# A change to a kernel

A Trainium2 kernel in raw Bass. Each change is traced through the code before it is run; then its result is given, and at the end why.

## The inputs

From the reference program:

~~~python
D_MODEL = 1024
BATCH = 1
SEQ = 256
DEPTH = 2
GRID_W = 64
CTX_LEN = 256
N_MIXERS = 2
NORM_EPS = 1e-6
DN_QK_HEADS = 8
DN_V_HEADS = 16
DN_HEAD_K = 128
DN_HEAD_V = 128
DN_KEY_DIM = DN_QK_HEADS * DN_HEAD_K
DN_VAL_DIM = DN_V_HEADS * DN_HEAD_V
DN_CONV_DIM = 2 * DN_KEY_DIM + DN_VAL_DIM
DN_CONV_K = 5
DN_CHUNK = 64
DN_IN_DIM = DN_CONV_DIM + DN_VAL_DIM + 4 * DN_V_HEADS
DT_MIN = 0.001
DT_MAX = 0.1
ATT_Q_HEADS = 8
ATT_KV_HEADS = 2
ATT_HEAD_DIM = 128
ATT_Q_DIM = ATT_Q_HEADS * ATT_HEAD_DIM
ATT_KV_DIM = ATT_KV_HEADS * ATT_HEAD_DIM
ATT_IN_DIM = ATT_Q_DIM + 2 * ATT_KV_DIM + ATT_Q_DIM
ATT_BLOCK = 128
ROPE_THETA = 10000.0
N_DN_LAYERS = (DEPTH + N_MIXERS - 1) // N_MIXERS
N_ATT_LAYERS = DEPTH // N_MIXERS
F32 = jnp.float32
DEPTH_2 = 1
SSM_INNER = D_MODEL
SSM_HEAD_DIM = 64
SSM_HEADS = SSM_INNER // SSM_HEAD_DIM
SSM_GROUPS = 2
SSM_STATE = 128
SSM_CONV = 5
SSM_CHUNK = 128
SSM_CONV_DIM = SSM_INNER + 2 * SSM_GROUPS * SSM_STATE
RWKV_DIM = D_MODEL // 2
def setup_inputs(seed=0):
    out = dict(first_inputs(seed))
    for name, value in second_inputs(seed + 1).items():
        if name != "x":
            out[name + "_2"] = value
    return out
def setup_inputs(seed=0):
    import zlib
    import numpy as np
    out = dict(_drawn_inputs(seed))
    spreads = {}
    factors = {'norm_g': 6.199,
     'dn_o_norm_g': 8.0,
     'att_q_norm_g': 8.0,
     'att_k_norm_g': 8.0,
     'ssm_conv_b_2': 3.872,
     'ssm_d_2': 25.423,
     'rwkv_w_up_2': 3.593,
     'rwkv_a0_2': 3.328,
     'rwkv_a_up_2': 5.298,
     'rwkv_k_k_2': 101.581,
     'rwkv_k_a_2': 2.794,
     'rwkv_ln_w_2': 4.522,
     'rwkv_ln_b_2': 22.853,
     'hgrn_norm_w_2': 3.966,
     'ssm_norm_w_2': 4.314,
     'norm2_w_2': 2.899}
    for name, (base, spread) in spreads.items():
        noise = np.random.default_rng([zlib.crc32(name.encode()), seed]).standard_normal(out[name].shape)
        drawn = base * np.exp(spread * noise) if base else spread * noise
        out[name] = __import__('jax').numpy.asarray(drawn.astype(out[name].dtype))
    for name, factor in factors.items():
        out[name] = (out[name] * factor).astype(out[name].dtype)
    return out
~~~

## The kernel

This version passes the check below. Parts that the changes do not touch are left out, as marked.

~~~python
import math
from contextlib import ExitStack, contextmanager
import numpy as np
import concourse.bass as bass
from concourse import mybir
F32 = mybir.dt.float32
ALU = mybir.AluOpType
ACT = mybir.ActivationFunctionType
AX = mybir.AxisListType
P = 128
D = 1024
KT = D // P
CTX = 256
SEQ = 256
TOK = CTX + SEQ
TT = TOK // P
CHUNK = 1024
SLOTS = 6
EPS = 1e-6
LEVELS = 7
QK_HEADS = 8
V_HEADS = 16
DN_GROUP = 6
ATT_Q = 8
ATT_KV = 2
# ... lines 26 to 82 left out
    return np.concatenate([np.asarray(m, np.float32) for m in tiles.values()], axis=1)
# ... lines 84 to 90 left out
    return np.concatenate([np.cos(ang), np.sin(ang)], axis=1).astype(np.float32)
# ... lines 92 to 99 left out
def inverse_root(nc, pool, C, x, ready, done, n=1):
    pool.wait_ge(ready, n)
# ... lines 102 to 106 left out
    return last
def spread(nc, C, out, cols, n):
    for i in range(n):
# ... lines 110 to 116 stand in the diff
        self.taken = 0
    def take(self):
        self.taken += 1
        first = self.FIRST + self.SIZE * self.turn
# ... lines 121 to 124 left out
def stage(nc, names):
    with ExitStack() as es:
        words = (names + " act_own dve_own pool_own").split()
        first = sets.take()
        assert len(words) <= Sets.SIZE
# ... lines 130 to 132 left out
        nc.sync.sem_clear(range(first, first + len(words)))
class Stream:
    def __init__(self, nc, w, sbuf, sems):
        self.nc, self.w, self.sbuf, self.sems = nc, w, sbuf, sems
        self.at, self.set, self.ready, self.cleared = 0, 0, 0, 0
    def slot(self, c):
        return self.sbuf[:, self.set, c, :]
    def loaded(self, c):
        return self.sems[self.set][c]
    def load(self, sp, which, c, index):
        src = self.w[bass.ds(index, 1)].rearrange("a p n -> p (a n)")
        sp.dma_start(self.sbuf[:, which, c, :], src).then_inc(self.sems[which][c], 16)
    def begin(self, per_body):
        sp = self.nc.sync
        for c in range(per_body, self.ready):
            sp.wait_ge(self.sems[self.set][c], 16)
        if per_body < self.ready:
            sp.sem_clear(self.some(self.set, per_body, self.ready))
# ... lines 151 to 154 left out
        self.ready = per_body
    def ahead(self, sp, n, offset):
        for c in range(n):
            self.load(sp, 1 - self.set, c, offset + self.at + n + c)
    def some(self, which, lo, hi):
        first = self.sems[which][lo].num
        assert self.sems[which][hi - 1].num == first + hi - 1 - lo
        return range(first, first + hi - lo)
    def turn(self, n):
        self.nc.sync.sem_clear(self.some(self.set, 0, n))
        self.set = 1 - self.set
        self.cleared = sets.taken
    def drain(self):
        for c in range(self.ready):
            self.nc.sync.wait_ge(self.sems[self.set][c], 16)
            self.nc.sync.sem_clear(self.sems[self.set][c])
# ... lines 171 to 182 left out
    def groups(self, count, per_group, s, block, visitors):
        first = self.set
        @block.sync
        def _(sp):
            def visit(g, h, r):
                other = (first + h + 1) % 2
                if not (isinstance(g, int) and g == 0):
                    sp.wait_ge(s["used"], g)
                if isinstance(g, int) and g == count - 1:
                    sp.sem_clear(self.some(other, 0, SLOTS))
# ... lines 193 to 195 left out
            sp.wait_ge(s["used"], count)
            sp.sem_clear(self.some((first + count - 1) % 2, 0, per_group))
        for decorate, run in visitors:
            decorate(run)
    def in_stage(self, count, per_group, summed, block, through=None, between={}):
        first = self.set
        through = through or [per_group * g for g in range(count + 1)]
        @block.sync
        def _(sp):
            for g in range(count):
                other = (first + g + 1) % 2
                if g:
                    sp.wait_ge(summed, through[g])
                if g == count - 1:
                    sp.sem_clear(self.some(other, 0, SLOTS))
# ... lines 211 to 214 left out
            sp.wait_ge(summed, through[count])
            sp.sem_clear(self.some((first + count - 1) % 2, 0, per_group))
    def wait(self, pe, h, r, c):
        pe.wait_ge(self.sems[(self.set + h) % 2][c], r * 16 + 16)
    def chunk(self, h, c):
        return self.sbuf[:, (self.set + h) % 2, c, :]
    def passed(self, count, per_group):
        self.set = (self.set + count) % 2
        self.at += count * per_group
class Beside:
    def __init__(self, nc, st, src, dst, per_body, places, s, n, half_tanh=False):
        self.nc, self.st, self.src, self.dst, self.per_body, self.places, self.s, self.n = nc, st, src, dst, per_body, places, s, n
        self.how = {"func": ACT.Tanh, "scale": 0.5} if half_tanh else {"func": ACT.Copy}
        self.summed = self.copied = self.part = 0
    def sum_tile(self, pe):
# ... lines 230 to 232 left out
        pe.wait_ge(self.st.loaded(c), 16)
        if c >= len(self.places):
            pe.wait_ge(self.s["x_out"], c + 1 - len(self.places))
        accumulate(self.nc, self.places[c % len(self.places)], [self.st.slot(c)[:, P * k:P * k + P] for k in range(KT)],
                   [self.src(k) for k in range(KT)]).then_inc(self.s["x_summed"], 1)
        self.summed += 1
    def products(self, pe, count):
        for at in range(self.part, self.part + count):
            c, k = at // KT, at % KT
            place = self.places[c % len(self.places)]
            if k == 0:
                pe.wait_ge(self.st.loaded(c), 16)
                if c >= len(self.places):
                    pe.wait_ge(self.s["x_out"], c + 1 - len(self.places))
# ... lines 247 to 258 left out
class BesideGroups(Beside):
    per_group = 1
    def products(self, pe, count):
        for at in range(self.part, self.part + count):
# ... lines 263 to 265 left out
            if k == 0:
                self.st.wait(pe, g % 2, g // 2, slot)
                if c >= len(self.places):
                    pe.wait_ge(self.s["x_out"], c + 1 - len(self.places))
# ... lines 270 to 289 left out
def linear(nc, st, bank, count, per_body, src, n_tok, evacuate, k_tiles=KT):
    held = k_tiles if k_tiles < 8 else -(-k_tiles // 8) * 8
    tiles = per_body * 8 // held
    banks = min(8, 2 * tiles)
# ... lines 294 to 298 left out
    with stage(nc, "used summed evacuated") as (s, block):
        def tensor(pe):
            def visit(g, h, r):
                for m in range(tiles):
                    q = h * tiles + m
                    if not (isinstance(g, int) and g * tiles + m < before(q)):
                        pe.wait_ge(s["evacuated"], g * tiles + (m + 1 - before(q)))
                    for k in range(k_tiles):
                        c, b = (m * held + k) // 8, (m * held + k) % 8
                        if b == 0 or k == 0:
                            st.wait(pe, h, r, c)
                        mm = nc.tensor.matmul(bank[q % banks][:, 0:n_tok], st.chunk(h, c)[:, P * b:P * b + P], src(k),
                                              start=(k == 0), stop=(k == k_tiles - 1))
                    mm.then_inc(s["summed"] if m < tiles - 1 else s["used"], 1)
            walk(pe, count, visit)
        def vector(dve):
            def visit(g, h, r):
                for m in range(tiles):
                    if m == tiles - 1:
                        dve.wait_ge(s["used"], g + 1)
                    else:
                        dve.wait_ge(s["summed"], g * (tiles - 1) + (m + 1))
                    evacuate(g * tiles + m, bank[(h * tiles + m) % banks]).then_inc(s["evacuated"], 1)
            walk(dve, count, visit)
# ... lines 323 to 328 stand in the diff
def opening(nc, st, bank, C, h, h_loaded, begin_loads, c_cols, g_cols, bias, mod, u, sc, o_source, o_scale, silu_c, pick, row_sums, row_turn,
            make_front, front_names, buffers, load_held):
    gated, v_t, k_t, state, rn, raw, inv_t, short, eye, lower, half, hc, hs, conv_cols = buffers
    count = 4
    streams = ((0, CTX, 1), (CTX, SEQ, 0))
    sq = gated[:, 0:KT, :]
# ... lines 335 to 354 left out
    with stage(nc, names + front_names) as (s, block):
        front = make_front(s)
        @block.sync
        def _(sp):
            for g in range(count - 1):
                if g:
                    sp.wait_ge(s["used"], 4 * g)
                for c in range(4):
                    st.load(sp, (first + g + 1) % 2, c, st.at + 4 * (g + 1) + c)
            for n in range(2):
                which = (first + n) % 2
                sp.wait_ge(s["used"], 4 * (count - 1 + n))
                if n:
                    sp.sem_clear(st.some(which, 0, SLOTS))
# ... lines 369 to 382 left out
        def _(pe):
            def group(g):
                for p in range(4):
                    st.wait(pe, g % 2, g // 2, p)
# ... lines 387 to 389 left out
                mm.then_inc(s["used"], 4)
# ... lines 391 to 439 left out
        def _(act):
# ... lines 441 to 445 left out
            for g in range(count):
                act.wait_ge(s["used"], 4 * g + 4)
# ... lines 448 to 568 left out
    nc.sync.sem_clear(h_loaded)
    st.at += 4 * count
    st.ready = DN_GROUP
    st.turn(DN_GROUP)
    st.at += DN_GROUP
# ... lines 574 to 580 stand in the diff
        acc = sb("acc", [P, 4, TOK])
        y = sb("y", [P, 4, TOK])
        zs_of = [sb(f"zs{i}", [P, 2, TOK]) for i in range(2)]
        rn = sb("rn", [P, 2, TOK])
        qn = sb("qn", [P, TOK])
        kn = sb("kn", [P, TOK])
        v_t = sb("v_t", [P, TT, 2, P])
        k_t = sb("k_t", [P, TT, P])
        gram_kq = sb("gram_kq", [P, 2, TOK])
        gram, kq = gram_kq[:, 0, :], gram_kq[:, 1, :]
        dec = sb("dec", [P, 2, TOK])
        dec_of = (dec[:, 0, :], dec[:, 1, :], rn[:, 0, :], rn[:, 1, :])
        a_t = sb("a_t", [P, 4, TOK])
        zt = sb("zt", [P, 2, TOK])
        qkd = spare[:, 4:8, :]
        inv_t = sb("inv_t", [P, 4, TOK])
# ... lines 597 to 618 left out
        short = es.enter_context(nc.sbuf_tensor("short", [P, 3 * P], mybir.dt.bfloat16))
# ... lines 620 to 636 left out
        class Front:
# ... lines 638 to 642 left out
            def products(self, pe, count):
                for at in range(self.at, self.at + count):
                    m, k = at // KT, at % KT
                    g = self.index
                    if k == 0:
                        if g is None:
                            pe.wait_ge(st.loaded(m), 48 if m < 4 else 16)
                        else:
                            st.wait(pe, g % 2, g // 2, m)
                        if m >= len(self.places):
                            pe.wait_ge(self.s["raw_out"], self.up("raw_out", m + 1 - len(self.places)))
                        if m == 1 and g is not None and g < 4:
                            pe.wait_ge(self.s["m_added"], 2 * g + 2)
# ... lines 656 to 658 left out
                    if k == KT - 1:
                        mm.then_inc(self.s["proj"], 1)
                self.at += count
            def keep(self, act, link, m):
                act.wait_ge(self.s["proj"], self.up("proj", m + 1))
# ... lines 664 to 669 left out
            def gate(self, act, link, j):
                act.wait_ge(self.s["proj"], self.up("proj", 5 + j))
                bank_m = self.places[(4 + j) % len(self.places)]
                link(nc.scalar.activation(self.zs[:, j, :], bank_m[:, :], ACT.Copy))
                link(nc.scalar.activation(zt[:, j, :], bank_m[:, :], ACT.Tanh, scale=0.5), self.s["gate_in"])
# ... lines 675 to 745 left out
        held = gated[:, KT:2 * KT, :].rearrange("p (c a) t -> p c (a t)", a=2)
# ... lines 747 to 761 left out
        def load_rest(sp, r, p):
            sp.dma_start(held[:, p, :], ada[4 * r + p]).then_inc(m_sems[p], 16)
        front_names = ("proj raw_out conv tanh silu squared ssum mean root spread kq_norm grams kq_done scal rows dec_ready chained "
                       "gate_in")
        opening(nc, st, bank, C, spare, h_loaded, begin_loads, c_cols, g_cols, biases[0], mods[0], u, sc, o_source, o_scale, silu_c, pick,
                row_sums, row_turn, lambda s: Front(s, zs_of[0], hs_of[0]), front_names,
# ... lines 768 to 774 stand in the diff
            first_set = st.set
            @block.sync
            def _(sp):
                for g in range(QK_HEADS - 1):
                    other = (first_set + g + 1) % 2
                    for q in range(8 if g < 4 else 0):
# ... lines 781 to 796 stand in the diff
                        fronts[n - 1] if n else None, lambda name, count: COUNTS[name] * n + count)
            def pool_head(pool, link, n):
                zs, col, front, made, due = head(n)
                more = front is not None
                if more:
                    front.root(pool)
                inverse_root(nc, pool, C, ms[:, :], s["o_mean"], s["o_root"], n + 1)
                o3 = od[:, 0, :, :].rearrange("p t (j e) -> p (t j) e", j=2)
                link(nc.gpsimd.tensor_tensor(o3, o3, ms[:, :].unsqueeze(2).to_broadcast([P, 2 * TT, P]), ALU.mult), s["o_norm"])
                if not more:
                    link(nc.gpsimd.memset(lower[:, :, :, half(0)], 0.0))
            def tensor_head(pe, n):
                zs, col, front, made, due = head(n)
                more = front is not None
# ... lines 811 to 816 stand in the diff
                    return a_t[half(rows), c, P * t + 64 * cols:P * t + 64 * cols + 64]
                if made:
                    made.products(pe, KT // 2)
                for c in (0, 2, 1, 3):
                    if made:
                        pe.wait_ge(s["chained"], made.up("chained", c + 1))
                        pe.wait_ge(s["dec_ready"], made.up("dec_ready", 3 + c // 2 if c < 3 else 4))
                        pe.wait_ge(s["o_out"], 2 * n)
# ... lines 825 to 869 left out
                def rest_sums(r, p0):
                    if r and p0 == 0:
                        pe.wait_ge(s["m_added"], r)
                    for p in (p0, p0 + 1):
                        pe.wait_ge(m_sems[p], 16 * r + 16)
                        row_sums(pe, bank[7], held[:, p, :], p).then_inc(s["m_used"], 1)
                def rest_turn(r):
                    pe.wait_ge(s["m_rows"], r + 1)
                    row_turn(pe, bank[7], mod_rows).then_inc(s["m_turned"], 1)
# ... lines 879 to 932 left out
                ahead(LAST)
                pe.wait_ge(s["low_act"], due("low_act", 1))
                pe.wait_ge(s["low_dve"], due("low_dve", 1))
                for step in range(TT):
                    for d in range(2 if step else 0):
# ... lines 938 to 940 left out
                            pe.wait_ge(s["qs_out"], due("qs_out", 2 * step - 2))
                        at = 2 * P * d
                        nc.tensor.matmul(bank[0][:, at:at + 2 * P], tile(kn, t), state[:, d, :],
# ... lines 944 to 950 stand in the diff
                            pe.wait_ge(s["r_ready"], due("r_ready", r - 1))
                        for j in range(2):
# ... lines 953 to 959 stand in the diff
                        if step == 0:
                            pe.wait_ge(s["qkd_ready"], due("qkd_ready", 4))
                        for j in range(2):
                            mm = nc.tensor.matmul(tile(bank[3 + d], j), tile(qkd[:, 2 * j + d, :], t),
                                                  tile(vn[:, d, :], j), start=True, stop=True)
                        if step < TT - 1:
# ... lines 966 to 972 stand in the diff
                    pe.wait_ge(s["qs_out"], due("qs_out", 2 * TT - 2))
                    front.rows(pe, 0)
                    front.rows(pe, 1)
                    ahead(1)
                    pe.wait_ge(s["s_ready"], due("s_ready", 2 * TT))
                    front.spread(pe)
                    ahead(REST)
                    front.grams(pe)
# ... lines 981 to 986 stand in the diff
                    for t in range(TT):
                        mm = nc.tensor.transpose(tile(bank[3 + j], t), od[:, 0, t, P * j:P * j + P], C("ident"))
                    mm.then_inc(s["o_turned"], 1)
                if more:
# ... lines 991 to 996 stand in the diff
                if made:
                    made.gate(act, link, 1)
# ... lines 999 to 1003 left out
                def rest_rows(r):
                    act.wait_ge(s["m_used"], 4 * r + 4)
                    link(nc.scalar.activation(mod_rows, bank[7][:, :], ACT.Copy), s["m_rows"])
# ... lines 1007 to 1054 left out
                act.wait_ge(s["o_sum"], due("o_sum", 1))
                link(nc.scalar.activation(o_sq, od[:, 0, :, :].rearrange("p t e -> p (t e)"), ACT.Square), s["o_sqd"])
                if more:
# ... lines 1058 to 1061 left out
                    act.wait_ge(s["o_mean"], due("o_mean", 1))
# ... lines 1063 to 1067 left out
            def vector_head(dve, link, n):
                zs, col, front, made, due = head(n)
                more = front is not None
                def output(j):
                    dve.wait_ge(s["o_turned"], due("o_turned", j + 1))
                    link(nc.vector.scalar_tensor_tensor(gated[:, 2 * n + j, :], bank[3 + j][:, :], o_cols, zs[:, j, :],
                                                        ALU.mult, ALU.mult), s["o_out"])
                def rest_add(r):
                    dve.wait_ge(s["m_turned"], r + 1)
                    out, bias = modulation(r)
                    link(nc.vector.tensor_tensor(out, bank[7][:, 0:8].rearrange("p (j c) -> p j c", c=2), bias, ALU.add), s["m_added"])
# ... lines 1079 to 1143 left out
                link(nc.vector.tensor_tensor(od[:, 0, :, :], od[:, 0, :, :], od[:, 1, :, :], ALU.add), s["o_sum"])
                if more:
                    front.silu(dve, link, 2)
                dve.wait_ge(s["o_sqd"], due("o_sqd", 1))
                link(nc.vector.tensor_reduce(ms[:, :], o_sq.rearrange("p (a e) -> p a e", e=P), AX.X, ALU.add))
                link(nc.vector.tensor_scalar(ms[:, :], ms[:, :], 1.0 / P, EPS, ALU.mult, ALU.add), s["o_mean"])
# ... lines 1150 to 1163 left out
            def _(pool):
                link = Chain(pool, s["pool_own"])
                for n in range(QK_HEADS):
                    pool_head(pool, link, n)
            @block.tensor
            def _(pe):
                for n in range(QK_HEADS):
                    tensor_head(pe, n)
            @block.scalar
            def _(act):
                link = Chain(act, s["act_own"])
                for n in range(QK_HEADS):
                    scalar_head(act, link, n)
            @block.vector
            def _(dve):
# ... lines 1179 to 1185 stand in the diff
    with ExitStack() as es:
        sb = lambda name, shape: es.enter_context(nc.sbuf_tensor(name, shape, F32))
        ksq = sb("att_ksq", [P, ATT_KV * TOK])
        qsq = sb("att_qsq", [P, 2, 2 * SEQ])
        rc = sb("att_rc", [P, ATT_KV * TT + 4])
# ... lines 1191 to 1194 left out
        pr = sb("att_pr", [P, 2, 4, TOK])
# ... lines 1196 to 1207 left out
        with stage(nc, names) as (s, block):
# ... lines 1209 to 1217 left out
            def _(pe):
# ... lines 1219 to 1228 left out
                def scores(i, n):
                    if n == 0:
                        pe.wait_ge(s["q_ready"], i + 1)
                    if i == 0 and n == 0:
                        pe.wait_ge(s["k_ready"], ATT_KV)
# ... lines 1234 to 1246 left out
                def outs(i, j):
                    pe.wait_ge(s["turned_out"], 4 * i + 2 * j + 2)
                    if i and j == 0:
                        pe.wait_ge(s["gated"], i)
# ... lines 1251 to 1257 left out
                pe.wait_ge(s["k_sq"], ATT_KV)
                column_sums(nc, C, bank[7], ksq, ATT_KV * TT)
                pe.wait_ge(s["q_sq"], 1)
                column_sums(nc, C, bank[7][:, ATT_KV * TT:], qsq[:, 0, :], 4).then_inc(s["sums"], 1)
                pe.wait_ge(s["v_out"], ATT_KV)
# ... lines 1263 to 1296 left out
            def _(act):
# ... lines 1298 to 1302 left out
                def gate(i):
                    if i:
                        act.wait_ge(s["gated"], i)
                    link(nc.scalar.activation(zt[:, :], z_of(i), ACT.Tanh, scale=0.5), s["tanh"])
# ... lines 1307 to 1341 left out
            def _(dve):
# ... lines 1343 to 1347 left out
                def scaled(i):
                    dve.wait_ge(s["spread"], ATT_KV + i + 1)
# ... lines 1350 to 1376 left out
                dve.wait_ge(s["k_rot"], ATT_KV)
# ... lines 1378 to 1419 left out
def ssd_heads(nc, st, bank, C, cs, src, w_dt, dt_rows, a_rows, loaded, p, sc, conv, conv_bias, d_cols, work, ys, p_rw):
# ... lines 1421 to 1433 left out
    with stage(nc, names) as (s, block):
# ... lines 1435 to 1441 left out
        def _(pe):
            def step_rows():
                pe.wait_ge(*loaded)
# ... lines 1445 to 1816 left out
def rwkv_heads(nc, st, bank, banks, C, cs, ps, lw, aa, kk, y_all, v_all, work, src, beside):
# ... lines 1818 to 1824 left out
    chunk = lambda t, hf: slice(P * t + 64 * hf, P * t + 64 * hf + 64)
# ... lines 1826 to 2196 left out
            link(nc.vector.tensor_tensor(y[:, :, :], y[:, :, :], g_t[:, :, :], ALU.mult), s["ready"])
# ... lines 2198 to 2211 left out
def hgrn_heads(nc, st, bank, banks, C, cs, p, lf, kf, w_cols, yh, work, src, beside, tiles, per_group):
# ... lines 2213 to 2219 left out
    count = tiles // per_group
    share = lambda L: tiles * KT * (L + 1) // steps - tiles * KT * L // steps
    st.begin(per_group)
    with stage(nc, names) as (s, block):
# ... lines 2224 to 2231 left out
        def _(pe):
# ... lines 2233 to 2281 left out
            def output_sums(i):
                pe.wait_ge(s["o_sq"], i + 1)
                pe.wait_ge(s["sd_ready"], min(i + 2, HG))
                column_sums(nc, C, bank[7], osq, ST).then_inc(s["o_sum"], 1)
# ... lines 2286 to 2309 left out
        def _(act):
# ... lines 2311 to 2319 left out
            def output(i):
                act.wait_ge(s["outed"], levels * (i + 1))
                link(nc.scalar.activation(yh[:, i, :].rearrange("p (t e) -> p t e", t=ST), banks[:, 4:6, 0:P], ACT.Copy), s["o_in"])
                if i:
                    act.wait_ge(s["o_sum"], i)
# ... lines 2325 to 2343 left out
        def _(dve):
# ... lines 2345 to 2377 left out
            def mean(i):
                dve.wait_ge(s["o_sum"], i + 1)
# ... lines 2380 to 2408 left out
def start_loads(nc, pairs, sem):
    for dst, src in pairs:
        nc.sync.dma_start(dst, src).then_inc(sem, 16)
    return 16 * len(pairs)
def finish_loads(nc, total, sem):
    nc.sync.wait_ge(sem, total)
    nc.sync.sem_clear(sem)
# ... lines 2416 to 2418 left out
def build(nc, a, out, col_at):
    with ExitStack() as top:
        used = {}
        def sb(name, shape, es=top):
            used[name] = used.get(name, 0) + 1
            return es.enter_context(nc.sbuf_tensor(f"{name}_{used[name]}", shape, F32))
        banks = top.enter_context(nc.psum_tensor("banks", [P, 8, 512], F32))
        bank = [banks[:, i, :] for i in range(8)]
        w_sems = [[top.enter_context(nc.semaphore(f"w{i}_{c}")) for c in range(SLOTS)] for i in range(2)]
        small = top.enter_context(nc.semaphore("small"))
        late = top.enter_context(nc.semaphore("late"))
# ... lines 2430 to 2434 left out
        st = Stream(nc, a["w"], w_ring, w_sems)
        def cc(name, n0=0, n1=None):
            lo, n = col_at[name]
# ... lines 2438 to 2449 left out
        with ExitStack() as es:
            const = sb("const_first", [P, len(FIRST_NAMES) * P], es)
            C, CS = tiles_of(FIRST_NAMES, const)
            gated = sb("gated", [P, 2 * KT, TOK], es)
            mods = [sb(f"mod{i}", [P, 24, 2], es) for i in range(2)]
            with ExitStack() as l0:
# ... lines 2456 to 2467 left out
                start_loads(nc, [(h[:, :, :], a["h"].rearrange("p (k t) -> p k t", k=KT))], late)
                with ExitStack() as e3:
                    work = tail_work(TOK, e3)
                    gs = sb("gs", [P, KT, 2], e3)
                    streams = ((0, CTX, 1), (CTX, SEQ, 0))
                    def gated_add(m, ps, link, done):
# ... lines 2474 to 2477 left out
                    def modulated(s, tail):
                        nxt = mods[1]
                        def first(dve, link):
                            for c in range(2):
                                link(nc.vector.tensor_scalar(gs[:, :, c], nxt[:, 8:16, c], 1.0, None, ALU.add))
                                link(nc.vector.tensor_tensor(gs[:, :, c], gs[:, :, c], cc("norm_g", 8, 16), ALU.mult))
# ... lines 2484 to 2490 stand in the diff
                            for k in range(KT):
                                act.wait_ge(s["scaled"], k + 1)
                                for t0, tn, c in streams:
                                    link(nc.scalar.activation(u[:, k, t0:t0 + tn], u[:, k, t0:t0 + tn], ACT.Identity,
# ... lines 2495 to 2502 stand in the diff
                pqz = sb("pqz", [P, 2 * ATT_Q, SEQ], l1)
                kf = sb("kf", [P, ATT_KV, TOK], l1)
                v_t = sb("v_t1", [P, ATT_KV, TT, P], l1)
                rope = sb("rope", [P, 2 * SEQ], l1)
                loads = start_loads(nc, [(rope[:, :], a["rope"])], small)
                project(nc, st, bank, 2, 4, lambda k: u[:, k, CTX:TOK], SEQ, pqz)
                finish_loads(nc, loads, small)
                attention(nc, st, bank, C, pqz, pkv, cc("qg"), cc("kg"), rope, kf, v_t, gated, lambda k: u[:, k, CTX:TOK])
                with ExitStack() as e3:
                    work = tail_work(SEQ, e3)
                    second = [sb("tail2_" + name, [P] + d, e3) for name, d in (("sq", [2, SEQ]), ("acc", [SEQ]), ("rs", [ST]))]
                    def gated_add(m, ps, link, done):
                        dst = h[:, m, CTX:TOK]
# ... lines 2516 to 2523 left out
                    residual_norm(nc, st, bank, C, 2, 4, lambda k: gated[:, k, 0:SEQ], 8, h, CTX, SEQ, gated_add, work, both,
                                  make=DoubleTail)
# ... lines 2526 to 2538 left out
        C, _ = tiles_of((), None)
# ... lines 2540 to 2543 left out
        with ExitStack() as es:
# ... lines 2545 to 2549 left out
            work = [sb("ssd_" + n, [P] + d, es) for n, d in (
# ... lines 2551 to 2556 left out
            nc.sync.sem_clear(small)
# ... lines 2558 to 2561 left out
        with ExitStack() as es:
# ... lines 2563 to 2566 left out
            with ExitStack() as e3:
# ... lines 2568 to 2578 left out
                nc.sync.sem_clear(late)
                nc.sync.sem_clear(small)
# ... lines 2581 to 2586 left out
            with ExitStack() as e3:
                work = [sb("rw_" + n, [P] + d, e3) for n, d in (
# ... lines 2589 to 2606 left out
        with ExitStack() as es:
            with ExitStack() as e3:
                work = [sb("hg_" + n, [P] + d, e3) for n, d in (
# ... lines 2610 to 2612 left out
        with ExitStack() as es:
            mixer_out(nc, st, bank, C, (ys, yr, yh), early, gates, h, hold, late, tail_work(SEQ, es), u, cc("norm2_w"))
            nc.sync.sem_clear(late)
        with ExitStack() as es:
# ... lines 2617 to 2622 left out
            def stored(s, tail):
                def sync(block):
                    @block.sync
                    def _(sp):
                        for k in range(KT):
                            sp.wait_ge(s["scaled"], k + 1)
                            sp.dma_start(out[:, SEQ * k:SEQ * k + SEQ], u[:, k, CTX:TOK]).then_inc(late, 16)
                        sp.wait_ge(late, 16 * KT)
                        sp.sem_clear(late)
# ... lines 2632 to 2634 left out
def swiglu(nc, st, bank, src, out, th):
    count = FF // 2
    st.begin(4)
    with stage(nc, "used tanh doubled done") as (s, block):
        def tensor(pe):
            def visit(g, h, r):
                if not isinstance(g, int) or g >= 2:
                    pe.wait_ge(s["done"], g * 2 - 2)
                for m in range(4):
                    st.wait(pe, h, r, m)
                    mm = accumulate(nc, bank[4 * h + m][:, 0:SEQ], [st.chunk(h, m)[:, P * k:P * k + P] for k in range(KT)],
                                    [src(k) for k in range(KT)])
                mm.then_inc(s["used"], 1)
            walk(pe, count, visit)
        def scalar(act):
            def visit(g, h, r):
                act.wait_ge(s["used"], g + 1)
# ... lines 2652 to 2674 left out
class NormTail:
    NAMES = "evacuated squared added sums mean root spread scaled"
    def __init__(self, nc, C, s, bank, h, lo, n, work, base=0):
        self.nc, self.C, self.s, self.bank, self.h, self.lo, self.n, self.base = nc, C, s, bank, h, lo, n, base
        self.sq, self.acc, self.rs = work
        self.tiles = n // P
    def tile(self, k):
        return self.h[:, k, self.lo:self.lo + self.n]
    def square(self, act, link, k):
        act.wait_ge(self.s["evacuated"], self.base + k + 1)
# ... lines 2685 to 2693 left out
    def sums(self, pe):
        pe.wait_ge(self.s["added"], KT - 1)
        column_sums(self.nc, self.C, self.bank, self.acc, self.tiles).then_inc(self.s["sums"], 1)
        pe.wait_ge(self.s["root"], 1)
        spread(self.nc, self.C, self.bank, self.rs, self.tiles).then_inc(self.s["spread"], 1)
# ... lines 2699 to 2705 left out
    def scale(self, dve, link, u, g_cols, roots=None):
# ... lines 2707 to 2710 left out
class DoubleTail(NormTail):
# ... lines 2712 to 2721 left out
        link(self.nc.scalar.activation(out, self.tile(k), ACT.Square, scale=self.g_cols[:, k:k + 1]), self.s["second_squared"])
# ... lines 2723 to 2727 left out
    def sums(self, pe):
# ... lines 2729 to 2731 left out
        column_sums(self.nc, self.C, self.bank[:, self.tiles:], self.acc2, self.tiles).then_inc(self.s["sums"], 1)
        pe.wait_ge(self.s["root"], 1)
        spread(self.nc, self.C, self.bank2, self.rs, self.tiles).then_inc(self.s["spread"], 1)
        pe.wait_ge(self.s["second_root"], 1)
        spread(self.nc, self.C, self.bank, self.rs2, self.tiles).then_inc(self.s["second_spread"], 1)
# ... lines 2737 to 2739 left out
    def mean(self, dve, link):
        dve.wait_ge(self.s["sums"], 1)
        first = self.rs[:, 0:self.tiles]
        link(self.nc.vector.tensor_scalar(first, self.bank[:, 0:self.tiles], 1.0 / D, EPS, ALU.mult, ALU.add), self.s["mean"])
        dve.wait_ge(self.s["root"], 1)
        link(self.nc.vector.tensor_tensor(self.rs2[:, :], first, first, ALU.mult))
        link(self.nc.vector.scalar_tensor_tensor(self.rs2[:, :], self.bank[:, self.tiles:2 * self.tiles], 1.0 / D, self.rs2[:, :],
# ... lines 2747 to 2763 stand in the diff
        def _(pool):
# ... lines 2765 to 2786 stand in the diff
                                              start=(k == 0), stop=(k == KT - 1))
                mm.then_inc(s["used"], 1)
        @block.scalar
        def _(act):
# ... lines 2791 to 2793 left out
            if "scalar" in more:
                more["scalar"](act, link)
        @block.vector
        def _(dve):
            link = Chain(dve, s["dve_own"])
            if "first" in more:
                more["first"](dve, link)
# ... lines 2801 to 2808 stand in the diff
            tail.mean(dve, link)
            more["vector"](dve, link)
        if "sync" in more:
            more["sync"](block)
    st.passed(groups, per_body)
def mixer_out(nc, st, bank, C, branches, early, gates, h, hold, reloaded, work, u, g_cols):
    banks = 6
    units = [(b, m) for b in range(4) for m in range(KT)]
    through = [0, 4, 8, 16, 24, 28, 32]
    st.begin(4)
    with stage(nc, "used mixed " + NormTail.NAMES) as (s, block):
        tail = NormTail(nc, C, s, bank[7], h, CTX, SEQ, work, 3 * KT)
        def reload(sp):
            sp.wait_ge(s["evacuated"], KT)
            sp.dma_start(early, hold).then_inc(reloaded, 16)
        st.in_stage(6, 4, s["used"], block, through, {3: reload})
# ... lines 2825 to 2828 left out
        def _(pe):
            for q, (b, m) in enumerate(units):
                if q >= banks:
                    pe.wait_ge(s["evacuated"], q + 1 - banks)
                per_chunk = 2 if b in (1, 2) else 1
                g, c = divmod((0, 8, 12, 16)[b] + m // per_chunk, 4)
                st.wait(pe, g % 2, g // 2, c)
                k_tiles = KT // per_chunk
# ... lines 2837 to 2842 left out
                mm.then_inc(s["used"], 1)
# ... lines 2844 to 2850 left out
        def _(dve):
            link = Chain(dve, s["dve_own"])
            for q, (b, m) in enumerate(units):
# ... lines 2854 to 2857 left out
                dve.wait_ge(s["used"], q + 1)
                if b < 3:
                    link(nc.vector.scalar_tensor_tensor(own, own if b else early[:, m, :], 1.0, ps, ALU.add, ALU.mult), s["evacuated"])
# ... lines 2861 to 2863 left out
                    link(nc.vector.scalar_tensor_tensor(tail.tile(m), ps, 0.5, tail.tile(m), ALU.mult, ALU.add), s["evacuated"])
# ... lines 2865 to 2870 left out
def fm(w, cols=None):
    k, m = w.shape
    return w.reshape(k // P, P, m // P, P).transpose(2, 1, 0, 3).reshape(m // P, P, k)
# ... lines 2874 to 2877 left out
def half_chunks(w):
    k, m = w.shape
    t = w.reshape(4, P, m // P, P).transpose(2, 0, 1, 3).reshape(-1, 8, P, P)
    return t.transpose(0, 2, 1, 3).reshape(-1, P, CHUNK)
def row_chunks(w):
    k, m = w.shape
    return w.reshape(k // 256, 2, P, m // 512, 512).transpose(3, 0, 2, 1, 4).reshape(-1, P, CHUNK)
def vec(v):
    return np.asarray(v).reshape(-1, P).T
def layout(x):
    f = lambda n: np.asarray(x[n])
    w_in = f("dn_w_in")[0]
    heads = []
    for h in range(QK_HEADS):
        at = [1024 + P * h, P * h, 2048 + 2 * P * h, 2048 + 2 * P * h + P, 4096 + 2 * P * h, 4096 + 2 * P * h + P]
        heads.append(np.concatenate([w_in[:, c:c + P] for c in at], axis=1))
# ... lines 2894 to 2900 stand in the diff
    order = [t for h in range(QK_HEADS) for t in (8 + h, h, 16 + 2 * h, 17 + 2 * h)]
    conv = conv[order].transpose(1, 0, 2).reshape(P, 160)
    parts = {"c": np.stack([vec(x["c"]), vec(x["c_ctx"])], axis=2).reshape(P, 16), "norm_g": vec(x["norm_g"]),
# ... lines 2904 to 2906 left out
    col_at, at = {}, 0
# ... lines 2908 to 2911 left out
    both = np.concatenate([f("ctx")[0], f("x")[0]], axis=0)
    arrays = {
        "w": np.concatenate(stream, axis=0),
        "h": both.T.reshape(KT, P, TOK).transpose(1, 0, 2).reshape(P, KT * TOK),
# ... lines 2916 to 2962 left out
~~~

## The check

Each version is built for the chip and then run in the instruction-level simulator with its race detector on. The run must end, and the outputs must be finite and agree with the reference within bounds. A version can fail by a data race, a semaphore race, a deadlock, NaN or inf, wrong values, a read of memory that it has not written, or a refusal by the build. The simulator fills memory that was never written with NaN and refuses most reads of bytes that still belong to an earlier tile. The race detector takes semaphore waits and drains, with what follows from them, as order. Queue order serves between TensorE's matmuls and transposes, except in the row-tile case below; on another engine it does not order a compute instruction's write after an earlier compute instruction's read, whatever the distance. It also counts as data races, when nothing orders them, two engines on one PSUM bank and 32-partition quadrant, reads included; two matmuls from different row tiles of one tiling mode into one bank and quadrant; and two Pool instructions in which different Q7 cores both read or both write the same 16 partitions, the cores being counted from each operand's start partition. A wait on an engine's compute instruction covers its earlier compute instructions. Most reads of SBUF or PSUM bytes last written under another tensor's name are refused, padding included.

## Change 1, to the kernel above

~~~diff
--- before.py
+++ after.py
@@ -110,7 +110,7 @@
         last = nc.tensor.transpose(out[:, P * i:P * i + P], cols[:, i:i + 1].to_broadcast([P, P]), C("ident"))
     return last
 class Sets:
-    SIZE = 58
+    SIZE = 60
     FIRST = 120
     def __init__(self):
         self.turn = 0
@@ -323,6 +323,7 @@
             dve.wait_ge(s["evacuated"], count * tiles)
         st.groups(count, per_body, s, block, ((block.tensor, tensor), (block.vector, vector)))
     st.passed(count, per_body)
+OUT_BEGUN, OUT_GROUP, OUT_BANKS = 3, 5, (6, 7, 5, 0, 1, 2, 3, 4)
 G, NGC, BETA, NEG_EG, EG, BEND, GL = range(7)
 QUANT = 7
 PER_HEAD = QUANT * 4 * TT
@@ -574,7 +575,8 @@
 def delta_heads(nc, st, bank, banks, C, CS, u, sc, conv_cols, o_source, o_scale, gated, spare, h_loaded, begin_loads, c_cols, g_cols, biases,
                 mods, ada, m_sems):
     order = ((0, 1, 2, 3), (1, 0, 3, 2))
-    LAST, SCAN, REST = 1, (((0, 2, 3), (3, 3, 3), (3, 3, 3), (4, 3, 0)), ((0, 2, 2), (3, 2, 2), (3, 3, 3), (4, 3, 0))), 2
+    LAST, SCAN, REST = 1, (((0, 2, 3), (3, 3, 3), (3, 3, 3), (4, 3, 0)), ((0, 2, 2), (3, 2, 2), (3, 3, 3), (4, 3, 0)),
+                                ((0, 3, 3), (3, 3, 2), (3, 3, 2), (3, 3, 0))), 2
     with ExitStack() as es:
         sb = lambda name, shape: es.enter_context(nc.sbuf_tensor(name, shape, F32))
         raw = sb("raw", [P, 4, 2, SEQ + 4])
@@ -768,7 +770,7 @@
                 (gated, v_t, k_t, state, rn, raw, inv_t, short, eye, lower, half, hc, hs_of[0], conv_cols), lambda sp, p: load_rest(sp, 0, p))
         names = ("a_done p_ready bc_done t_ready t_turned t_out turned turned_out off_sum off_act off_dve whole_act whole_dve "
                  "low_sum low_act low_dve qkd_ready z_ready ks_done qs_done r_ready qs_out x_done vn_ready os_done s_ready "
-                 "o_sum o_sqd o_mean o_root o_norm o_turned o_out m_used m_rows m_turned m_added ")
+                 "o_sum o_sqd o_mean o_root o_norm o_turned o_out m_used m_rows m_turned m_added begun ")
         st.begin(DN_GROUP)
         with stage(nc, names + front_names) as (s, block):
             fronts = [Front(s, zs_of[(n + 1) % 2], hs_of[(n + 1) % 2], n) for n in range(QK_HEADS - 1)]
@@ -781,16 +783,18 @@
                         if 8 * g + q + 4 < 32:
                             sp.wait_ge(s["m_used"], 8 * g + q + 1)
                             load_rest(sp, 2 * g + 1 + q // 4, q % 4)
-                    if g == QK_HEADS - 2:
-                        sp.wait_ge(s["proj"], DN_GROUP * g)
-                        sp.sem_clear(st.some(other, 0, SLOTS))
                     for c in range(DN_GROUP):
                         sp.wait_ge(s["proj"], DN_GROUP * g + c + 1)
                         st.load(sp, other, c, st.at + DN_GROUP * (g + 1) + c)
-                sp.sem_clear(st.some((first_set + QK_HEADS - 2) % 2, 0, DN_GROUP))
+                last_set = (first_set + QK_HEADS) % 2
+                sp.sem_clear(st.some(last_set, 0, SLOTS))
+                for c in range(OUT_GROUP):
+                    st.load(sp, last_set, c, st.at + DN_GROUP * QK_HEADS + c)
                 sp.wait_ge(s["m_added"], 8)
                 for p in range(4):
                     sp.sem_clear(m_sems[p])
+                sp.wait_ge(s["begun"], OUT_BEGUN)
+                sp.sem_clear(st.some(1 - last_set, 0, DN_GROUP))
             def head(n):
                 hs = hs_of[n % 2]
                 return (zs_of[n % 2], lambda q, c, t: col_of(hs, q, c, t), fronts[n] if n < QK_HEADS - 1 else None,
@@ -811,6 +815,26 @@
                 def ahead(count):
                     if more:
                         front.products(pe, count)
+                    else:
+                        out_part(count)
+                def out_product(m, k):
+                    mm = nc.tensor.matmul(bank[OUT_BANKS[m]][:, :], st.chunk(1, 2 * m + k // KT)[:, P * (k % KT):P * (k % KT) + P],
+                                          gated[:, k, :], start=(k == 0), stop=(k == 2 * KT - 1))
+                    return mm
+                def out_part(count):
+                    for at in range(out_at[0], out_at[0] + count):
+                        m, k = divmod(at, 2 * KT - 2)
+                        if k % KT == 0:
+                            st.wait(pe, 1, (QK_HEADS - 1) // 2, 2 * m + k // KT)
+                        out_product(m, k)
+                    out_at[0] += count
+                def out_rest():
+                    pe.wait_ge(s["o_out"], due("o_out", 2))
+                    for m in range(OUT_BEGUN):
+                        for k in (2 * KT - 2, 2 * KT - 1):
+                            mm = out_product(m, k)
+                        mm.then_inc(s["begun"], 1)
+                out_at = [0]
                 def block_of(a, n, hb):
                     return a[half(hb), 64 * n:64 * n + 64]
                 def a_block(c, t, rows, cols):
@@ -944,7 +968,7 @@
                                          start=True, stop=True).then_inc(s["ks_done"], 1)
                         nc.tensor.matmul(bank[1][:, at:at + 2 * P], tile(qn, t), state[:, d, :],
                                          start=True, stop=True).then_inc(s["qs_done"], 1)
-                    ahead(SCAN[n >= 4][step][0])
+                    ahead(SCAN[(n >= 4) + (not more)][step][0])
                     for d in range(2):
                         r, t = 2 * step + d, order[d][step]
                         if step:
@@ -953,7 +977,7 @@
                             mm = nc.tensor.matmul(tile(bank[2], 2 * d + j), tile(inv_t[:, 2 * j + d, :], t),
                                                   tile(resid[:, d, :], j) if step else v_t[:, t, j, :], start=True, stop=True)
                         mm.then_inc(s["x_done"], 1)
-                    ahead(SCAN[n >= 4][step][1])
+                    ahead(SCAN[(n >= 4) + (not more)][step][1])
                     for d in range(2):
                         r, t = 2 * step + d, order[d][step]
                         pe.wait_ge(s["vn_ready"], due("vn_ready", r + 1))
@@ -966,7 +990,7 @@
                             mm = nc.tensor.matmul(bank[3 + d][:, 2 * P:4 * P], k_t[:, t, :], ve[:, d, :],
                                                   start=True, stop=True)
                         mm.then_inc(s["os_done"], 1)
-                    ahead(SCAN[n >= 4][step][2])
+                    ahead(SCAN[(n >= 4) + (not more)][step][2])
                 if more:
                     front.sums(pe)
                     ahead(REST)
@@ -981,6 +1005,7 @@
                     ahead(REST)
                     pe.wait_ge(s["kq_done"], front.up("kq_done", 2))
                 else:
+                    ahead(OUT_BEGUN * (2 * KT - 2) - out_at[0])
                     pe.wait_ge(s["s_ready"], due("s_ready", 2 * TT))
                 pe.wait_ge(s["o_norm"], due("o_norm", 1))
                 for j in range(2):
@@ -991,6 +1016,8 @@
                     front.rows(pe, 2)
                     front.rows(pe, 3)
                     ahead((DN_GROUP - 1) * KT - front.at)
+                else:
+                    out_rest()
             def scalar_head(act, link, n):
                 zs, col, front, made, due = head(n)
                 more = front is not None
@@ -1179,7 +1206,8 @@
                 link = Chain(dve, s["dve_own"])
                 for n in range(QK_HEADS):
                     vector_head(dve, link, n)
-        st.passed(QK_HEADS - 1, DN_GROUP)
+        st.passed(QK_HEADS, DN_GROUP)
+        st.ready = OUT_GROUP
 def attention(nc, st, bank, C, pqz, pkv, qg, kg, rope, kf, v_t, gated, src):
     pairs = ATT_Q // 2
     st.begin(4)
@@ -2484,7 +2512,7 @@
                         def vector(dve, link):
                             for k in range(KT):
                                 link(nc.vector.tensor_tensor(u[:, k, :], h[:, k, :], bank[7][:, :], ALU.mult), s["scaled"])
-                            dve.wait_ge(s["used"], KT + 1)
+                            dve.wait_ge(s["used"], KT + 1 - OUT_BEGUN)
                             for c in range(2 * ATT_KV):
                                 link(nc.vector.tensor_copy(pkv[:, c, :], bank[c][:, :]))
                         def scalar(act, link):
@@ -2495,8 +2523,8 @@
                                                               bias=nxt[:, k, c:c + 1], scale=gs[:, k, c:c + 1]),
                                          s["made"] if t0 else None)
                         return {"first": first, "vector": vector, "scalar": scalar}
-                    residual_norm(nc, st, bank, C, 4, 4, lambda k: gated[:, k, :], 16, h, 0, TOK, gated_add, work, modulated, late,
-                                  then=lambda k: u[:, k, :])
+                    residual_norm(nc, st, bank, C, 2, OUT_GROUP, lambda k: gated[:, k, :], 16, h, 0, TOK, gated_add, work, modulated, late,
+                                  then=lambda k: u[:, k, :], begun=OUT_BEGUN, places=OUT_BANKS, through=[0, 3, 5])
                 nc.sync.sem_clear(late)
             with ExitStack() as l1:
                 mod = mods[1]
@@ -2747,17 +2775,17 @@
                                                  ALU.mult, ALU.mult))
         link(self.nc.vector.tensor_scalar(self.rs2[:, :], self.rs2[:, :], EPS, None, ALU.add), self.s["second_mean"])
         dve.wait_ge(self.s["spread"], 1)
-def residual_norm(nc, st, bank, C, count, per_body, src, k_tiles, h, lo, n, gate, work, finish, loaded=None, make=NormTail, then=None):
+def residual_norm(nc, st, bank, C, count, per_body, src, k_tiles, h, lo, n, gate, work, finish, loaded=None, make=NormTail, then=None,
+                  begun=0, places=(0, 1, 2, 3, 4, 5, 0, 1), through=None):
     held = -(-k_tiles // 8) * 8
     tiles = per_body * 8 // held
-    banks = 6
     st.begin(per_body)
     with stage(nc, "used made " + make.NAMES) as (s, block):
         tail = make(nc, C, s, bank[7], h, lo, n, work)
-        through = [tiles * g for g in range(count + 1)]
+        through = through or [tiles * g for g in range(count + 1)]
         groups = count
         if then is not None:
-            groups, through = count + 1, through + [KT + 1]
+            groups, through = count + 1, through + [KT + 1 - begun]
         st.in_stage(groups, per_body, s["used"], block, through)
         more = finish(s, tail)
         @block.gpsimd
@@ -2765,22 +2793,24 @@
             tail.root(pool)
         @block.tensor
         def _(pe):
-            for m in range(KT):
-                if m >= banks:
-                    pe.wait_ge(s["evacuated"], m + 1 - banks)
+            for m in range(begun, KT):
+                if places[m] in places[:m]:
+                    pe.wait_ge(s["evacuated"], places.index(places[m]) + 1)
                 for k in range(k_tiles):
-                    at = m * held + k
+                    at = (m - begun) * held + k
                     g, c = divmod(at // 8, per_body)
                     if at % 8 == 0:
                         st.wait(pe, g % 2, g // 2, c)
-                    mm = nc.tensor.matmul(bank[m % banks][:, 0:n], st.chunk(g % 2, c)[:, P * (at % 8):P * (at % 8) + P], src(k),
+                    mm = nc.tensor.matmul(bank[places[m]][:, 0:n], st.chunk(g % 2, c)[:, P * (at % 8):P * (at % 8) + P], src(k),
                                           start=(k == 0), stop=(k == k_tiles - 1))
                 mm.then_inc(s["used"], 1)
             tail.sums(pe)
             if then is not None:
+                for c in range(2 * ATT_KV, per_body):
+                    st.wait(pe, count % 2, count // 2, c)
                 for k in range(KT):
                     pe.wait_ge(s["made"], k + 1)
-                    for c in range(per_body):
+                    for c in range(2 * ATT_KV):
                         if k == 0:
                             st.wait(pe, count % 2, count // 2, c)
                         mm = nc.tensor.matmul(bank[c][:, 0:n], st.chunk(count % 2, c)[:, P * k:P * k + P], then(k),
@@ -2801,8 +2831,9 @@
             if loaded is not None:
                 dve.wait_ge(loaded, 16)
             for m in range(KT):
-                dve.wait_ge(s["used"], m + 1)
-                gate(m, bank[m % banks], link, s["evacuated"])
+                if m >= begun:
+                    dve.wait_ge(s["used"], m + 1 - begun)
+                gate(m, bank[places[m]], link, s["evacuated"])
                 if m:
                     tail.add(dve, link, m - 1)
             tail.add(dve, link, KT - 1)
@@ -2894,7 +2925,7 @@
     ada = f("ada_w")
     att = f("att_w_in")[0]
     stream = [row_chunks(ada[0][:, 0:2 * D]), fm(np.concatenate(heads, axis=1)), fm_tiles(f("dn_w_out")[0]),
-              fm(att[:, 1024:1536]), fm(att[:, 0:1024]), fm(att[:, 1536:2560]), fm(f("att_w_out")[0])]
+              fm(att[:, 1024:1536]), np.zeros((1, P, CHUNK), np.float32), fm(att[:, 0:1024]), fm(att[:, 1536:2560]), fm(f("att_w_out")[0])]
     stream += second_stream(f)
     stream.append(np.zeros((SLOTS, P, CHUNK), np.float32))
     conv = f("dn_conv_w")[0].T.reshape(32, P, 5)
~~~

### Trace

1. Hunks in order.
 - `SIZE` 58→60, `FIRST` 120: semaphore sets.
 - Constants `OUT_BEGUN, OUT_GROUP, OUT_BANKS = 3, 5, (6, 7, 5, 0, 1, 2, 3, 4)`.
 - `SCAN` gains a third row, for the last head.
 - New semaphore name `begun`.
 - Sync loop: the clear at `g == QK_HEADS - 2` goes. After the loop come a clear of `last_set`, five loads, a wait on `begun` and a clear of the other set.
 - Tensor head: `out_product`, `out_part`, `out_rest`, `out_at`, touching banks 6, 7, 5, `gated` and ring set `st.set + 1`.
 - Three `ahead(SCAN[...])` index changes, an `ahead` before the `s_ready` wait, and `out_rest()` at the end.
 - `st.passed(QK_HEADS, DN_GROUP)` and `st.ready = OUT_GROUP`.
 - Caller: wait `KT + 1 - OUT_BEGUN`; `residual_norm` with count 2, per_body 5, `through=[0, 3, 5]`.
 - `residual_norm`: `begun`, `places`, `through`, a wait for slots past 4, unwaited gates for `m < begun`.
 - Layout: one zero chunk after the four K/V chunks.

2. Semaphore set size. The main names are 13 + 13 + 12 = 38, the front names 18, the own words 3: 59. The old total was 58, exactly the old `SIZE`. 59 ≤ 60 holds. Two alternating sets end at 120 + 120 = 240, within the 256 semaphores per NeuronCore that the Trainium skill's overview gives. The line that updates `turn` is left out.

3. Ring in the delta stage. Group g of the stage is head g+1's weights, in set `first_set + g`. At g=6, `other = first_set + 1`, and chunks `st.at + 42 .. 47` go there: the first six chunks of `dn_w_out`. Is the slot free? Group 5 used it, with `proj` up to 36, and the load waits for 37 to 42, so the PE has finished. Without the clear, that set's semaphores have counted groups 1, 3, 5, 7: 16, 32, 48, 64. `st.wait(pe, 1, (QK_HEADS - 1) // 2, ...)` asks 3*16+16 = 64 on set `first_set + 1`. They match.

4. The clear of `last_set = (first_set + 8) % 2 = first_set`. Could the PE still wait there? Groups 0, 2, 4, 6 use it. Sync has passed `proj >= 42`, which front 6's last tile raises after its waits on all six slots. No wait or increment is outstanding. Five loads then take `st.at + 48 .. 52` into slots 0 to 4, which the same `proj` count shows to be read out.

5. The clear of `1 - last_set` follows `begun >= 3`. `out_rest` increments `begun` on the last matmul of m=0, 1, 2, after all six waits at 64. Three increments meet exactly 3, so no earlier value can pass.

6. Could this deadlock? In head 7 the PE's first `out_part` needs slot 0, loaded after `proj >= 37`, reached in head 6. Slot 5 needs `proj >= 42`, whose tile-5 products are `made.products`, before `ahead(LAST)` in PE order. The `m_added >= 8` wait comes after all these loads and belongs to the early heads. `out_rest` waits for `o_out`, which DVE raises after `o_turned`, and the PE issues those transposes earlier. There is no cycle.

7. Counts in head 7. `SCAN` index is (7 >= 4) + 1 = 2. LAST twice and four `ahead(1)` calls in `between` give 6, then step 0 reaches 12, step 1 reaches 20, step 2 reaches 28, step 3 reaches 34. `ahead(42 - 34)` adds 8. 42 = 3 * 14, with k from 0 to 13. Waits fall at k=0 and k=8, slots 2m and 2m+1. `out_rest` adds k=14 and 15, so `start` and `stop` fall once per bank.

8. Is `gated` ready? k ≤ 13 comes from heads 0 to 6. Before `ahead(LAST)`, the a-block loop does `pe.wait_ge(s["o_out"], 2 * n)`, 14 for n=7, under `if made`, which is true there. That covers k 0 to 13. k=14 and 15 wait on `due("o_out", 2)`. The `COUNTS` table is left out; literal uses of `2 * n` fix two per head, but whether the table holds that key is not shown.

9. Banks 6, 7, 5 in head 7. The scan uses 0, 1, 2, 3, 4, and the output transposes 3 and 4. Bank 7 served `row_sums` until `m_added` 8. Front products use `places`, and the wait on `m_added` at m=1 fits bank 7 as the second place, though the definition is left out. Can ACT still read front 6's gate banks? `made.gate(act, link, 1)` stands at the front of the ACT head, and in earlier heads the next front wrote its first places at the same point with no printed wait on the gate. That comparison alone is not proof; the covering ACT waits lie in omitted lines before `ahead(LAST)`. Bank 5 is first written at product 28, in step 3, well after `low_act` and `low_dve` and several `vn_ready` waits, which cover earlier DVE and ACT work. No printed line reads these banks at that time.

10. Handover. `passed(8, 6)` leaves the set at `first_set` and `at` +48; `ready = 5`, so `begin(5)` has nothing to discard. Six chunks are consumed, ten remain: 5 tiles * 2. PE tile m=3 starts at chunk 0; tile 5 straddles chunks 4 and 5; tile 7 ends on chunk 9. Group 0 ends with `used` 3, group 1 with 5, matching `[0, 3, 5]`; the K/V products make 6 = KT + 1 - 3.

11. `in_stage(3, 5, ...)`: g=0 loads `first + 1`, already cleared and read; g=1 loads `first` after 3; g=2 clears `first + 1` after 5 and loads the next group. Could the zero chunk's DMA still be in flight at the final clear? The PE waits for slot 4 at 1*16+16 = 32 before the last `used`; slot 4 had 16 from group 0. Closed. `passed(3, 5)` advances 15 = 10 + 4 + 1, matching the padded stream. `project` then uses per_body 4 with ready 5: `begin` waits for slot 4 and clears it.

12. New stage and PSUM. Eight distinct places mean no evacuation wait, and none is needed. Gates m=0 to 2 read banks written in the previous stage; sync's wait on `begun` and the block's end precede them. `tail.sums` writes bank 7, which held m=1, after `added >= 7`; those adds follow gate 1 on DVE. K/V products overwrite banks 0 to 3 after `made`, which follows scaling and all gates. For the attention call the defaults give m=6 a wait for 1 and m=7 for 2, the former counts, and `through` [0, 4, 8].

13. Weighing. Counts, slots, semaphores and chunk offsets agree throughout. The riskiest new access is the early PE writing of banks 6, 7 and 5 beside head 7's work. For bank 5 the `low_act`/`low_dve` waits close it; for 6 and 7 the same position was already used by the next front. `gated` is closed by the `o_out` wait of 14. The forecast is a pass, with residual doubt on omitted bank use and `COUNTS`.

Verdict before the run: it passes the check (chance of passing: 82 in 100).

### Result

The version passed the check. It also gave the right result on a Trainium2 chip.

## Why change 1 passed

A near version failed with a semaphore race:

~~~text
SemaphoreRace: SP (I-11205) clears semaphore 110:w1_4 from 32 to 0 but is not ordered after these increments of it, which may then land after it:
  SP (I-11196) (incremented it to 32)
~~~

From that version to this one:

~~~diff
--- before.py
+++ after.py
@@ -2807,4 +2807,6 @@
             tail.sums(pe)
             if then is not None:
+                for c in range(2 * ATT_KV, per_body):
+                    st.wait(pe, count % 2, count // 2, c)
                 for k in range(KT):
                     pe.wait_ge(s["made"], k + 1)
~~~

The place most easily broken is the padding chunk. With `OUT_GROUP` 5, every group fills slots 0 to 4, but `then` uses only the four K/V chunks, so its loop is now `for c in range(2 * ATT_KV)`. Nothing multiplies slot 4 of the third group, the `np.zeros((1, P, CHUNK), np.float32)` chunk.

At the end of `in_stage(3, 5, ...)` SP waits for `through[3]` = 6 on `used`, then runs `sp.sem_clear(self.some((first + count - 1) % 2, 0, per_group))` over slots 0 to 4. Of this group's loads, the `used` count here covers only those that PE waited for. The added loop `for c in range(2 * ATT_KV, per_body): st.wait(pe, count % 2, count // 2, c)` makes PE wait for 32 on slot 4 before the last `used`, so the clear follows the load.

The near version lacks exactly that loop. Its message names `w1_4`: SP (I-11205) clears it from 32, unordered after the increment to 32 by SP (I-11196). Value 32 is group 0's 16 plus the third group's 16, and the third group's load into slot 4 is the padding load.

The rule is the message's: a clear must be ordered after every earlier increment of the semaphore. The Trainium skill's DMA page adds that only the full count means all data landed. The kernel before the change waited on all four slots through `for c in range(per_body)`. What a late increment does on a chip was not run.

The trace in hindsight. The forecast was right. Step 11 decided it: it asked whether the zero chunk's load could still be in flight at the final clear and closed that with the wait for 1*16+16 = 32 on slot 4, the value in the near message. The counts recompute: 38 + 18 + 3 = 59 names; 6, 12, 20, 28, 34 and 8 more make 42 products; `through` is 3, 5, 6. Step 9 rested on left-out lines for the banks behind `places` and for ACT's last reads of 6 and 7, and step 8 on the left-out `COUNTS`. The pass settles both for the simulator, and the right result on the chip shows no visible harm there.

To carry over. When a group of loads is padded so that some slot is never consumed, check that a wait still covers that slot's load before the stage's final semaphore clear, since a count raised by the consumers may not cover a load none of them waited for.
